# A change to a kernel

A Trainium2 kernel in Tile. Each change is traced through the code before it is run; then its result is given, and at the end why.

## The inputs

From the reference program:

~~~python
D_MODEL = 1024
BATCH = 1
SEQ = 512
DEPTH = 2
HEAD_DIM = 64
N_SLOTS = D_MODEL // HEAD_DIM
SB_HEADS = N_SLOTS // 2
SB_WIDTH = SB_HEADS * HEAD_DIM
DIFF_HEADS = N_SLOTS // 4
DIFF_VDIM = 2 * HEAD_DIM
DIFF_WIDTH = DIFF_HEADS * DIFF_VDIM
DIFF_QK_WIDTH = DIFF_HEADS * 2 * HEAD_DIM
EVEN_IN = 3 * SB_WIDTH + 2 * DIFF_QK_WIDTH + DIFF_WIDTH
DIL_HEADS = N_SLOTS
ODD_IN = 3 * DIL_HEADS * HEAD_DIM
DIL_BRANCHES = ((128, 1), (512, 4), (2048, 16))
W_MAX = 2048
Q_BLOCK = 128
NUM_BUCKETS = 32
MAX_DISTANCE = 128
D_FF = 4 * D_MODEL
PLE_DIM = 256
N_EVEN = (DEPTH + 1) // 2
N_ODD = DEPTH // 2
NORM_EPS = 1e-6
SUBLN_EPS = 1e-5
NEG = -1e30
kernel_name = "hybrid_stickbreak_diff_dilated_trunk"
_drawn_inputs = setup_inputs
def setup_inputs(seed: int = 0) -> dict:
    key = jax.random.key(seed)
    ks = jax.random.split(key, 24)
    nrm = jax.random.normal
    f32 = jnp.float32
    D = D_MODEL
    return {
        "x": nrm(ks[0], (BATCH, SEQ, D), f32),
        "p": nrm(ks[1], (DEPTH, BATCH, SEQ, PLE_DIM), f32),
        "t5_table": 0.5 * nrm(ks[2], (NUM_BUCKETS, N_SLOTS), f32),
        "w_in_even": nrm(ks[3], (N_EVEN, D, EVEN_IN), f32) * D ** -0.5,
        "w_out_even": nrm(ks[4], (N_EVEN, SB_WIDTH + DIFF_WIDTH, D), f32) * (SB_WIDTH + DIFF_WIDTH) ** -0.5,
        "lambda_q1": 0.1 * nrm(ks[5], (N_EVEN, HEAD_DIM), f32),
        "lambda_k1": 0.1 * nrm(ks[6], (N_EVEN, HEAD_DIM), f32),
        "lambda_q2": 0.1 * nrm(ks[7], (N_EVEN, HEAD_DIM), f32),
        "lambda_k2": 0.1 * nrm(ks[8], (N_EVEN, HEAD_DIM), f32),
        "subln_g": 1.0 + 0.02 * nrm(ks[9], (N_EVEN, DIFF_VDIM), f32),
        "w_in_odd": nrm(ks[10], (N_ODD, D, ODD_IN), f32) * D ** -0.5,
        "w_out_odd": nrm(ks[11], (N_ODD, DIL_HEADS * HEAD_DIM, D), f32) * (DIL_HEADS * HEAD_DIM) ** -0.5,
        "norm_mix_g": 1.0 + 0.02 * nrm(ks[12], (DEPTH, D), f32),
        "norm_mlp_g": 1.0 + 0.02 * nrm(ks[13], (DEPTH, D), f32),
        "w_mlp_up": nrm(ks[14], (DEPTH, D, D_FF), f32) * D ** -0.5,
        "w_mlp_down": nrm(ks[15], (DEPTH, D_FF, D), f32) * D_FF ** -0.5,
        "norm_ple_g": 1.0 + 0.02 * nrm(ks[16], (DEPTH, D), f32),
        "w_ple_gate": nrm(ks[17], (DEPTH, D, D), f32) * D ** -0.5,
        "w_ple_proj": nrm(ks[18], (DEPTH, PLE_DIM, D), f32) * PLE_DIM ** -0.5,
        "final_norm_g": 1.0 + 0.02 * nrm(ks[19], (D,), f32),
    }
def setup_inputs(seed=0):
    import zlib
    import numpy as np
    out = dict(_drawn_inputs(seed))
    spreads = {}
    factors = {'lambda_q1': 8.0,
     'lambda_k2': 2.956,
     'subln_g': 5.209,
     'norm_mix_g': 2.82,
     'norm_mlp_g': 2.744,
     'norm_ple_g': 8.0,
     'final_norm_g': 2.841}
    for name, (base, spread) in spreads.items():
        noise = np.random.default_rng([zlib.crc32(name.encode()), seed]).standard_normal(out[name].shape)
        drawn = base * np.exp(spread * noise) if base else spread * noise
        out[name] = __import__('jax').numpy.asarray(drawn.astype(out[name].dtype))
    for name, factor in factors.items():
        out[name] = (out[name] * factor).astype(out[name].dtype)
    return out
~~~

## The kernel

This version passes the check below. Parts that the changes do not touch are left out, as marked.

~~~python
import math
from contextlib import ExitStack
from itertools import chain
import numpy as np
import concourse.bass as bass
import concourse.tile as tile
from concourse import mybir
from concourse.masks import make_identity
from concourse._compat import with_exitstack
F32 = mybir.dt.float32
F32R = mybir.dt.float32r
I32 = mybir.dt.int32
AF = mybir.ActivationFunctionType
ALU = mybir.AluOpType
AX = mybir.AxisListType
P = 128
D = 1024
S = 512
KT = D // P
QT = S // P
HD = 64
FF = 4 * D
PLE = 256
DEPTH = 2
NORM_EPS = 1e-6
SUBLN_EPS = 1e-5
LAMBDA_INIT = 0.8 - 0.6 * math.exp(-0.3 * 0)
BIG = 1e30
UL = 640
LOAD = (3, 1)
SHIFT = 96
COMBINE = ((0,), (1,), (2, 3), ())
WARM = 10
PVLAG = 2
GROUPS = ((2, 3, 0, 1), (0, 1, 2, 3))
SEVEN = {(1, 0), (1, 1), (1, 2), (2, 0), (2, 1), (2, 2), (3, 0), (3, 1)}
def _bucket(dist):
    n = np.maximum(dist, 0)
    nf = np.maximum(n, 1).astype(np.float32)
    large = 16 + (np.log(nf / np.float32(16)) / np.float32(math.log(8.0)) * np.float32(16)).astype(np.int32)
    return np.where(n < 16, n, np.minimum(large, 31))
# ... lines 42 to 61 left out
):
    nc = tc.nc
    uid = [0]
    def nm(s):
        uid[0] += 1
        return f"{s}_{uid[0]}"
    cpool = ctx.enter_context(tc.tile_pool(name="cpool", bufs=1))
    dpool = ctx.enter_context(tc.tile_pool(name="dpool", bufs=1, space=bass.MemoryType.DRAM))
    wpool = ctx.enter_context(tc.tile_pool(name="wpool", bufs=2))
    apool = ctx.enter_context(tc.tile_pool(name="apool", bufs=8))
    spool = ctx.enter_context(tc.tile_pool(name="spool", bufs=8))
    psum = ctx.enter_context(tc.tile_pool(name="psum", bufs=2, space=bass.MemoryType.PSUM))
    def const(shape, name, dtype=F32):
        return cpool.tile(shape, dtype, tag=name, name=name)
    T_BUFS = {"rs0": 1, "rs1": 1, "e": 5, "tmp": 1, "tmp2": 3}
    mix = []
    def t2k(tag, pool=None, dtype=F32):
        return (pool or (mix[0] if tag in ("tmp", "tmp2") else spool)).tile([P, S], dtype, tag=tag, name=nm(tag), bufs=T_BUFS.get(tag, 2))
    def col(name="c"):
        return mix[1].tile([P, 6], F32, tag="col", name=nm(name), bufs=10)
    PS_BUFS = {"mm": 2, "sc": 2, "tp": 2, "pv": 2}
    def ps(tag):
        return psum.tile([P, S], F32, tag=tag, name=nm(tag), bufs=PS_BUFS[tag])
    wide = ["mm", "mm", "sc", "sc", "tp", "tp", "pv", "pv"]
    wide_i = [0]
    def ps_wide():
        t = ps(wide[wide_i[0] % 8])
        wide_i[0] += 1
        return t
    lo_eng = [nc.gpsimd]
    def wload(src):
        raw = wpool.tile([P, src.shape[-1]], F32, tag="raw", name=nm("raw"), bufs=2)
        load[:] = [nc.sync.dma_start(raw, src).ins]
        return raw
    load = []
    def wsplit(raw, i, nk, n, pool=None):
        bufs = 4
        hi = (pool or wpool).tile([P, nk, n], F32R, tag="wh", name=nm("wh"), bufs=bufs)
        lo = (pool or wpool).tile([P, nk, n], F32R, tag="wl", name=nm("wl"), bufs=bufs)
# ... lines 101 to 111 left out
    def block(src, nk, n):
        raw = wload(src)
        return [wsplit(raw, i, nk, n) for i in range(src.shape[-1] // (nk * n))]
    warm_end = []
    def mm3(acc, lh, ll, rh, rl, start, stop, again=False):
        mm = nc.tensor.matmul(acc, lh, rh, start=start, stop=False, skip_group_check=again)
        if warm_end:
            order(mm.ins, warm_end.pop())
        nc.tensor.matmul(acc, lh, rl, start=False, stop=False, skip_group_check=again)
        return mm.ins, nc.tensor.matmul(acc, ll, rh, start=False, stop=stop, skip_group_check=again).ins
    def lin(acc, wh, wl, ahl, k0, nk, start=True, stop=True):
        for k in range(nk):
            ah, al = ahl[k0 + k]
            mm3(acc, wh[:, k], wl[:, k], ah, al, start and k == 0, stop and k == nk - 1)
    def lin_units(accs, ws, ahl, k0, nk, outer):
        pairs = [(i, k) for k in range(nk) for i in range(len(accs))] if outer else \
            [(i, k) for i in range(len(accs)) for k in range(nk)]
        for i, k in pairs:
            ah, al = ahl[k0 + k]
            mm3(accs[i], ws[i][0][:, k], ws[i][1][:, k], ah, al, k == 0, k == nk - 1)
            yield 2.0
    def run(units):
        for _ in units:
            pass
    LEAD = 8.0
    def interleave(units, total, steps):
        spent, at = -LEAD, 0
        for cost in units:
            spent += cost
            while at < len(steps) and at * (total - LEAD) < spent * len(steps):
                steps[at]()
                at += 1
        for step in steps[at:]:
            step()
    last_split, last_lo = [], []
    def split_tile(src, scale=None, bufs=8, behind=()):
        hi = apool.tile([P, S], F32R, tag="hi", name=nm("hi"), bufs=bufs)
        lo = apool.tile([P, S], F32R, tag="lo", name=nm("lo"), bufs=bufs)
        if scale is None:
            a = nc.scalar.activation(hi, src, AF.Copy)
            b = nc.vector.tensor_tensor(lo, src, hi.bitcast(F32), op=ALU.subtract)
            for later, earlier in zip((a, b), behind):
                order(later.ins, earlier)
        else:
            last_split[:] = [nc.scalar.activation(hi, src, AF.Copy, scale=scale).ins]
            last_lo[:] = [nc.vector.scalar_tensor_tensor(lo, src, scale, hi.bitcast(F32), op0=ALU.mult, op1=ALU.subtract).ins]
        return hi, lo
# ... lines 159 to 168 left out
    nc.vector.memset(eps_s, SUBLN_EPS)
    def rsqrt(y, t, mean, eps, eps_t, scale=1.0, tables=None):
        ln = nc.scalar.activation(y, mean, AF.Ln, bias=eps_t, scale=scale)
        if tables is not None:
            order(ln.ins, tables)
        ex = nc.scalar.activation(y, y, AF.Exp, scale=-0.5)
        nc.vector.tensor_tensor(t, y, y, op=ALU.mult)
        nc.vector.scalar_tensor_tensor(t, mean, eps / scale, t, op0=ALU.add, op1=ALU.mult)
        root[:] = [ex.ins, nc.vector.scalar_tensor_tensor(y, t, 3.0 / scale, y, op0=ALU.subtract, op1=ALU.mult).ins]
    root = []
    def use_tables(after):
        ins = nc.scalar.preload_act_table_set("natural_log_exp_and_others").ins
        for a in after:
            order(ins, a)
        return ins
    def order(later, earlier):
        tc.add_manual_dep(
            later, earlier.name,
            mybir.DependencyInfo(mybir.DependencyClass.NoSync, mybir.DependencyReason.DATA),
            reason="activation tables")
    late_add, gate = [], []
    class Norm:
        def __init__(self, kind, layer):
            self.kind, self.layer, self.hl, self.acc, self.adds = kind, layer, {}, None, []
        def done(self, k, stats=True, dma=None, defer=None):
            self.hl[k] = split_tile(h[k], gcol(self.kind, self.layer, k))
            if stats:
                self.stats(k, dma=dma, defer=defer)
        def stats(self, k, after=(), dma=None, defer=None):
            sq = dma if dma is not None and self.acc is not None else t2k("e" if self.acc else f"rs{(self.kind + self.layer) % 2}")
            act = nc.scalar.activation(sq, h[k], AF.Square)
# ... lines 200 to 210 left out
            else:
                add = nc.vector.tensor_tensor(self.acc, self.acc, sq, op=ALU.add)
                self.adds.append(add.ins)
                for a in late_add:
                    order(add.ins, a)
        def finish(self, tables=None, tag="tp"):
            mp = ps(tag)
            hi, lo = t2k("e", dtype=F32R), t2k("e", dtype=F32R)
            nc.scalar.activation(hi, self.acc, AF.Copy)
            nc.vector.tensor_tensor(lo, self.acc, hi.bitcast(F32), op=ALU.subtract)
            nc.tensor.matmul(mp, ones_r, hi, start=True, stop=False)
            nc.tensor.matmul(mp, ones_r, lo, start=False, stop=True)
            rsqrt(self.acc, t2k("e"), mp, NORM_EPS, eps_n, tables=tables)
            return self.acc
        def parts(self):
            return [self.hl[k] for k in range(KT)]
    def newton(y, x, t):
        nc.vector.tensor_tensor(t, y, y, op=ALU.mult)
        nc.vector.scalar_tensor_tensor(t, t, -0.5, x, op0=ALU.mult, op1=ALU.mult)
        nc.vector.scalar_tensor_tensor(y, t, 1.5, y, op0=ALU.add, op1=ALU.mult)
    def rsqrt_cols(dst, x, t):
        nc.vector.tensor_scalar(dst.bitcast(I32), x.bitcast(I32), 1, None, op0=ALU.arith_shift_right)
        nc.vector.tensor_scalar(
            dst.bitcast(I32), dst.bitcast(I32), -1, 0x5F3759DF, op0=ALU.mult, op1=ALU.add)
        for _ in range(3):
            newton(dst, x, t)
    def tok_cols(rstd):
        rp = ps("tp")
        for t in range(QT):
            nc.tensor.transpose(rp[:, t * P:(t + 1) * P], rstd[:, t * P:(t + 1) * P], ident)
        rc = mix[1].tile([P, QT], F32, tag="rcol", name=nm("rcol"), bufs=2)
        nc.vector.tensor_scalar(rc, rp.rearrange("p (t c) -> p t c", c=P)[:, :, 0], -0.5, None, op0=ALU.mult)
        return rc
    hall = const([P, KT, S], "h")
    h = [hall[:, k] for k in range(KT)]
    def gcol(kind, layer, k):
        j = 16 * kind + 8 * layer + k
        return gcols[:, j:j + 1]
# ... lines 249 to 256 left out
    raw0 = wpool.tile([P, 2 * KT * P], F32, tag="raw", name=nm("raw"), bufs=2)
    raw0v = raw0.rearrange("p (i k c) -> p i k c", i=2, k=KT)
    src0 = w_in[0, 0].rearrange("p (i k c) -> p i k c", i=2, k=KT)
    blk0 = [tuple(wpool.tile([P, KT, P], F32R, tag=t, name=nm(t), bufs=4) for t in ("wh", "wl")) for _ in range(2)]
# ... lines 261 to 273 left out
    urow = dpool.tile([2, 16, UL], F32, tag="urow", name="urow")
    def prepare():
        a, b, c, d = (mix[0].tile([P, S], F32, tag="bias", name=nm("prep"), bufs=4) for _ in range(4))
# ... lines 277 to 286 left out
        for c0, src, offm in ((0, a[0:32], (b[0:16], c[0:16])),
                              (512, d[0:32, 0:128], (d[0:16, 128:256], d[0:16, 256:384]))):
            up = ps("pv" if c0 == 0 else "tp")[0:16, 0:src.shape[-1]]
            nc.tensor.matmul(up, d[0:32, 384:400], src, start=True, stop=True)
            for l in range(2):
                nc.vector.scalar_tensor_tensor(offm[l], up, -1.0, offm[l], op0=ALU.mult, op1=ALU.add)
# ... lines 293 to 296 left out
        nc.vector.tensor_tensor(neglam, lsum[:, 1:2], lsum[:, 0:1], op=ALU.subtract)
        nc.vector.tensor_scalar(neglam, neglam, -LAMBDA_INIT, None, op0=ALU.add)
        nc.vector.tensor_scalar(gsub, gcols[:, 48:49], -0.5 * (D // P) * (1.0 - LAMBDA_INIT), None, op0=ALU.mult)
    pjd = dpool.tile([DEPTH, KT, P, S], F32, tag="pjd", name="pjd")
    def ple_units(layer):
        raw = wpool.tile([P, 2 * KT * P], F32, tag="raw", name=nm("raw"), bufs=2)
        nc.sync.dma_start(raw[:, 0:2 * S].rearrange("p (k c) -> p k c", k=2), pT[layer].rearrange("k p c -> p k c"))
        ph, pl = wsplit(raw, 0, 2, S)
        raw = wload(w_proj[layer])
        for c in range(2):
            wh, wl = wsplit(raw, c, 2, 512)
            for i in range(4):
# ... lines 309 to 316 left out
                t = mix[0].tile([P, S], F32, tag="bias", name=nm("pjt"), bufs=4) if i % 2 else t2k("tmp2")
                nc.scalar.activation(t, acc, AF.Copy)
                nc.sync.dma_start(pjd[layer, 4 * c + i], t)
                while late_copies and i == 3:
                    late_copies.pop()()
    late_copies = []
    KLB = 2
    kl_i = [0]
    def mixer(layer, norm, nxt):
        st = ExitStack()
        mpool = st.enter_context(tc.tile_pool(name=f"mpool{layer}", bufs=2))
        small = st.enter_context(tc.tile_pool(name=f"small{layer}", bufs=2))
        mix[:] = [mpool, small]
        klz = [[mpool.tile([P, S], F32R, tag=f"klz{s}{x}", name=nm("klz"), bufs=1) for x in range(KLB)]
# ... lines 331 to 334 left out
        NSLOT = 13
        pth = [mpool.tile([P, NSLOT, P], F32R, tag=f"pth{i}", name=nm("pth"), bufs=1) for i in range(2)]
        ptl = [mpool.tile([P, NSLOT, P], F32R, tag=f"ptl{i}", name=nm("ptl"), bufs=1) for i in range(2)]
# ... lines 338 to 340 left out
        keep = [] if layer else [small.tile([P, S + 8], F32, tag=f"keep{x}", name=nm("keep"), bufs=1) for x in range(2)]
        keep_i = [0]
        if keep:
            diag = mpool.tile([P, S], F32, tag="diag", name=nm("diag"), bufs=1)
# ... lines 345 to 350 left out
        def statistics():
            if not layer:
                for k in range(KT):
                    norm.stats(k, last_split)
            stat["rstd"] = norm.finish(use_tables(sig_tail) if layer else None)
        nblk = [0]
        def next_block():
            nblk[0] += 1
            return w_in[layer, nblk[0] - 1]
        first = []
        lead_in = ["sc", "sc", "mm", "mm", "pv", "tp"]
        oT = [mpool.tile([P, S], F32, tag=f"o{k}", name=nm("o"), bufs=1) for k in range(KT)]
        def project(g, cur):
            kind = "dil" if layer else ("sb" if g < 2 else "diff")
            start = not first
            first.append(g)
            v = mpool.tile([P, QT, 512], F32R, tag="v", name=nm("v"), bufs=2)
            def values():
                raw = wload(next_block())
                banks = [ps(lead_in.pop(0)) if start else ps("mm") for _ in range(QT // 2)]
                accs = [b[:, c:c + 256] for b in banks for c in (0, 256)]
                for half in range(2):
                    wh, wl = wsplit(raw, half, 4, 256)
                    if half and "rcol" not in stat:
                        stat["rcol"] = tok_cols(stat["rstd"])
                    for t in range(QT):
# ... lines 377 to 384 left out
            def evacuate_values(t0, accs):
                made = []
                for t, acc in enumerate(accs, t0):
# ... lines 388 to 390 left out
                    else:
                        src = acc.rearrange("p (a c) -> p a c", a=4)
                        vv = v[:, t, :].rearrange("p (a b c) -> p a b c", a=4, b=2)
                        vh, vl = vv[:, :, 0, :], vv[:, :, 1, :]
                    nc.scalar.activation(vh, src, AF.Copy, scale=sc)
                    made.append((vl, src, sc, vh))
                for vl, src, sc, vh in made:
                    nc.vector.scalar_tensor_tensor(vl, src, sc, vh.bitcast(F32), op0=ALU.mult, op1=ALU.subtract)
            heads = []
            def queries_keys():
                qscale = -0.5 * HD ** -0.5 if kind == "sb" else 0.5 * HD ** -0.5
                qk, waiting = [], []
                for isq in (True, False):
                    src = next_block()
                    lo_eng[0] = nc.vector if start else nc.gpsimd
# ... lines 406 to 408 left out
                    if start and isq:
                        yield from lin_units(accs, blk, ahl, 0, KT, True)
                        waiting = accs
                        continue
                    if start and not layer:
                        prepare()
                    for i, acc in enumerate(accs):
                        yield from lin_units([acc], [blk[i]], ahl, 0, KT, False)
                        if waiting:
                            statistics()
                            for x, held in enumerate(waiting):
                                evacuate(True, x, held, qk, qscale)
                            waiting = []
                        evacuate(isq, i, acc, qk, qscale)
            def evacuate(isq, i, acc, qk, qscale):
                rstd = stat["rstd"]
                late = not isq and i and layer == 0 and g in groups[2:]
                f = t2k("tmp") if late else acc
                nc.vector.scalar_tensor_tensor(f, acc, qscale if isq else -0.5, rstd, op0=ALU.mult, op1=ALU.mult)
                ends = [(slice(0, 64), slice(64, 128)), (slice(64, 128), slice(0, 64))]
                if isq:
                    qq = [mpool.tile([P, S], F32R, tag="qq", name=nm("qq"), bufs=5) for _ in ends]
                    for q, (a, b) in zip(qq, ends):
                        nc.scalar.activation(q[a], f[a], AF.Copy)
                    for q, (a, b) in zip(qq, ends):
                        nc.vector.tensor_tensor(q[b], f[a], q[a].bitcast(F32), op=ALU.subtract)
# ... lines 435 to 437 left out
                khs = [mpool.tile([P, S], F32R, tag="kh", name=nm("kh"), bufs=5) for _ in ends]
                kl_i[0] += 1
                def copies(which):
                    for s in which:
                        a, b = ends[s]
                        nc.scalar.activation(khs[s][a], f[a], AF.Copy)
                        nc.scalar.activation(khs[s][b], f[a], AF.Copy)
                    for s in which:
                        a = ends[s][0]
                        nc.vector.tensor_tensor(kls[s][a], f[a], khs[s][a].bitcast(F32), op=ALU.subtract)
# ... lines 448 to 461 left out
        def scores(hd, i):
            q, kh, kl = hd
            n = max(256, P * (i + 1))
            sp = ps("sc")
            qs = slice(i * P, (i + 1) * P)
            nc.tensor.matmul(sp[:, 0:n], q[:, qs], kh[:, 0:n], start=True, stop=False)
            nc.tensor.matmul(sp[:, 0:n], q[:, qs], kl[:, 0:n], start=False, stop=True)
            return sp
        def load_bias(slot):
            bt = mpool.tile([P, S], F32, tag="bias", name=nm("bias"), bufs=4)
            src = bass.AP(tensor=urow.tensor, offset=urow.offset + (layer * 16 + slot) * UL + 1, ap=[[1, P], [1, S]])
            nc.sync.dma_start(bt, src)
            return bt
        def soft(hd, bt, i, mn, s):
            n = P * (i + 1)
            sp = scores(hd, i)
            e = t2k("e")
            nc.vector.tensor_tensor_reduce(
                e[:, 0:n], sp[:, 0:n], bt[:, 0:n][:, ::-1], op0=ALU.add, op1=ALU.min,
                scale=1.0, scalar=3e38, accum_out=mn)
            nc.scalar.activation(e[:, 0:n], e[:, 0:n], AF.Exp, scale=-1.0, bias=mn, accum_out=s)
            return e
        def transpose(e, i):
            tp = ps("tp")
            for j in range(i + 1):
                nc.tensor.transpose(tp[:, j * P:(j + 1) * P], e[:, j * P:(j + 1) * P], ident)
            return tp
        def transposed(tp, i, pt):
            n = P * (i + 1)
            src = tp[:, 0:n].rearrange("p (j c) -> p j c", c=P)
            dh = pth[pt][:, i:i + 3 * i + 1:3, :]
            dl = ptl[pt][:, i:i + 3 * i + 1:3, :]
            a = nc.scalar.activation(dh, src, AF.Copy)
            evicts[:] = [a.ins, nc.vector.tensor_tensor(dl, src, dh.bitcast(F32), op=ALU.subtract).ins]
        evicts = []
        def pv(parts):
            op = ps("pv")
            nmm = len(parts) * QT
            c = 0
            for j in range(QT):
                s0, q0 = (11, 256) if j == 3 else (4 * j, P * j)
                for stat, pt in parts:
                    mov = pt[:, s0:3 * j + 4, :].rearrange("p a b -> p (a b)")
                    nc.tensor.matmul(op[:, q0:S], stat(j), mov, start=c == 0, stop=c == nmm - 1)
                    c += 1
            return op
        def attend(g, kind, v, heads):
            LAG = 3
# ... lines 510 to 513 left out
            def weights(x, i, evict):
# ... lines 515 to 529 left out
                if kind == "dil":
# ... lines 531 to 536 left out
                    nc.vector.reciprocal(r, s)
                    nc.scalar.activation(e[:, 0:n], e[:, 0:n], AF.Copy, scale=r)
                    return e
                evict()
                sp = scores(heads[x], i)
                e = t2k("e")
                kp = keep[keep_i[0] % len(keep)]
                keep_i[0] += 1
                kn = kp[:, S - n:S]
                nc.scalar.activation(e[:, 0:n], sp[:, 0:n], AF.Sigmoid)
                sg = nc.scalar.activation(kn, sp[:, 0:n], AF.Sigmoid, scale=-1.0)
                sig_tail[:] = [sg.ins]
                kr = kn[:, ::-1]
# ... lines 550 to 552 left out
            def combine(x):
                hi, lo = pth[pts[x]], ptl[pts[x]]
                if kind == "diff":
# ... lines 556 to 558 left out
                    o = oT[2 * g + x]
                    nc.scalar.activation(o, op, AF.Copy)
                    hi, rs, lo = t2k("tmp2", dtype=F32R), t2k("tmp2"), t2k("tmp2", dtype=F32R)
                    nc.scalar.activation(rs, op, AF.Square)
                    nc.scalar.activation(hi, rs, AF.Copy)
                    nc.vector.tensor_tensor(lo, rs, hi.bitcast(F32), op=ALU.subtract)
                    squares[x] = hi, rs, lo
                    return
                vs = lambda j: v[:, j, P * x:P * x + P]
# ... lines 568 to 570 left out
                o = oT[2 * g + x // 2]
                nc.scalar.activation(o[a], op[b], AF.Copy)
                nc.vector.tensor_tensor(o[a], op[a], o[a], op=ALU.add)
            def subnorm(x):
                o = oT[2 * g + x]
                hi, rs, lo = squares.pop(x)
                mp = ps("pv")
                nc.tensor.matmul(mp, ones_r, hi, start=True, stop=False)
                nc.tensor.matmul(mp, ones_r, lo, start=False, stop=True)
                rsqrt(rs, t2k("tmp2"), mp, SUBLN_EPS, eps_s, scale=float(D // P))
                nc.vector.scalar_tensor_tensor(o, o, gsub, rs, op0=ALU.mult, op1=ALU.mult)
            def step(n):
                m = n - LAG
                evict = lambda: None
                if 0 <= m < QT * nh:
                    tp = transpose(ready.pop(m), m % QT)
# ... lines 587 to 599 left out
        tiles = [2 * g + d for g in groups for d in range(2)]
        ohl = []
        def spread(units, every):
            for x, cost in enumerate(units):
                if x % every == 0 and len(ohl) < 6:
                    ohl.append(split_tile(oT[tiles[len(ohl)]]))
                yield cost
        def out_first(behind=()):
            for c in range(4):
                blk = block(w_outa[layer, c], 6, P)
                accs = [ps("mm") for _ in range(2)]
                for k, i in [(k, i) for k in range(6) for i in range(2)] if c == 0 else \
                        [(k, i) for i in range(2) for k in range(6)]:
                    if k == len(ohl):
                        ohl.append(split_tile(oT[tiles[k]], behind=behind if k else ()))
                    mm3(accs[i], blk[i][0][:, k], blk[i][1][:, k], *ohl[k], k == 0, k == 5)
                    yield 2.0
                    if k == 5:
                        nc.vector.tensor_tensor(h[2 * c + i], h[2 * c + i], accs[i], op=ALU.add)
# ... lines 619 to 640 left out
    HW = S // 2
    T1, B11, T3, B21, B22, T2, T4 = range(7)
    A22, A11, A21, A12 = range(4)
    part_d = dpool.tile([DEPTH, QT, P, D], F32, tag="part", name="part")
    def mlp(layer, fpool, norm, nxt):
        ahl = norm.parts()
        rstd, hidden, combos, nat, low, high = [], {}, [], [], [], []
        NCH = 4
        def quarter(dtype=F32):
            return fpool.tile([P, 2, S], dtype, tag="q", name=nm("q"), bufs=3)
        def differences(u):
            nc.vector.tensor_tensor(u[:, 0], u[:, 0], u[:, 1], op=ALU.subtract)
            nc.vector.tensor_tensor(u[:, 1], u[:, 3], u[:, 1], op=ALU.subtract)
            nc.vector.scalar_tensor_tensor(u[:, 3], u[:, 0], -1.0, u[:, 3], op0=ALU.mult, op1=ALU.subtract)
            nc.vector.scalar_tensor_tensor(u[:, 2], u[:, 3], -1.0, u[:, 2], op0=ALU.mult, op1=ALU.subtract)
        def combine_inputs(m):
            u = quarter().rearrange("p a c -> p (a c)").rearrange("p (a c) -> p a c", a=4)
            for j in range(2):
                k = 2 * m + j
                nc.scalar.activation(
                    u[:, 2 * j:2 * j + 2].rearrange("p a c -> p (a c)"), h[k], AF.Copy, scale=gcol(1, layer, k))
            differences(u)
            hi, lo = (fpool.tile([P, SHIFT * (not m and t == "th") + 4 * HW], F32R, tag=f"{t}{m}", name=nm(t), bufs=1)[:, -4 * HW:]
                      .rearrange("p (a c) -> p a c", a=4) for t in ("th", "tl"))
            nc.scalar.activation(hi, u, AF.Copy)
            nc.vector.tensor_tensor(lo, u, hi.bitcast(F32), op=ALU.subtract)
            (h0, l0), (h1, l1) = ahl[2 * m], ahl[2 * m + 1]
            left, right = slice(0, HW), slice(HW, S)
            combos.append({T1: (hi[:, 0], lo[:, 0]), T3: (hi[:, 1], lo[:, 1]), T4: (hi[:, 2], lo[:, 2]), T2: (hi[:, 3], lo[:, 3]),
                           B11: (h0[:, left], l0[:, left]), B21: (h1[:, left], l1[:, left]), B22: (h1[:, right], l1[:, right])})
        def split(src, pair=None):
            hi, lo = pair or [wpool.tile([P, 2, S], F32R, tag=t, name=nm(t), bufs=4) for t in ("wh", "wl")]
            high[:] = [nc.scalar.activation(hi, src, AF.Copy).ins]
            low[:] = [nc.vector.tensor_tensor(lo, src, hi.bitcast(F32), op=ALU.subtract).ins]
            return hi, lo
        def up_products(ch, c, u):
            rv = wload(w_up[layer, 4 * ch + c]).rearrange("p (s c) -> p s c", s=4)
            s13, s24, one = quarter(), quarter(), quarter(F32R)
            nc.vector.tensor_tensor(s13, rv[:, A22:A11 + 1], rv[:, A21:A21 + 1].to_broadcast([P, 2, S]), op=ALU.add)
            nc.vector.tensor_tensor(s24[:, 0], s13[:, 0], rv[:, A11], op=ALU.add)
            nc.vector.tensor_tensor(s24[:, 1], s24[:, 0], rv[:, A12], op=ALU.add)
            w41 = split(rv[:, A22:A11 + 1])
            w2 = split(rv[:, A12:A12 + 1], (one[:, 0:1], one[:, 1:2]))
            for a in last_snap:
                order(high[0], a)
            last_snap.clear()
            w24 = split(s24)
            w13 = split(s13)
            run0, first, second = (ps_wide()[:, 0:HW] for _ in range(3))
            snaps = [t2k(f"rs{layer % 2}"), t2k("e")]
            def product(acc, w, x, t, start, stop):
                for k in range(4):
                    cols = slice(k * P, k * P + P)
                    mm3(acc, w[0][:, x, cols], w[1][:, x, cols], *combos[k][t], start and k == 0, stop and k == 3, again=not start)
            def snap(x, acc):
                t = snaps[x // 2][:, (x % 2) * HW:(x % 2) * HW + HW]
                nc.scalar.activation(t, acc, AF.Copy)
                return t
            left, right = rstd[0][:, 0:HW], rstd[0][:, HW:S]
            product(run0, w41, 1, B11, True, True)
            s1 = snap(0, run0)
            product(first, w2, 0, B21, True, True)
            product(run0, w24, 0, T2, False, True)
            s2 = snap(1, run0)
            nc.vector.tensor_tensor(u[:, B11], first, s1, op=ALU.add)
            product(second, w13, 0, T1, True, True)
            r5 = snap(2, second)
            product(run0, w13, 1, T3, False, True)
            s3 = snap(3, run0)
            product(second, w24, 1, B22, False, True)
            nc.vector.tensor_tensor(u[:, B22], s3, r5, op=ALU.add)
            nc.vector.scalar_tensor_tensor(u[:, B22], u[:, B22], 0.0, right, op0=ALU.min, op1=ALU.mult)
            nc.vector.tensor_tensor(u[:, T3], second, s2, op=ALU.add)
            top, bottom = (u[:, x:x + 2].rearrange("p a c -> p (a c)") for x in (B11, B21))
            chain = [nc.vector.scalar_tensor_tensor(top, top, 0.0, rstd[0], op0=ALU.max, op1=ALU.mult).ins]
            chain.append(nc.scalar.activation(top, top, AF.Square, scale=0.5).ins)
            product(run0, w41, 0, T4, False, True)
            chain.append(nc.vector.scalar_tensor_tensor(u[:, B21], run0, 0.0, left, op0=ALU.min, op1=ALU.mult).ins)
            chain.append(nc.scalar.activation(bottom, bottom, AF.Square, scale=0.5).ins)
            return chain
        def up(ch, c):
            if (ch, c) not in SEVEN:
                blk = block(w_up[layer, 4 * ch + c], KT, P)
                accs = [ps_wide() for _ in range(2)]
                run(lin_units(accs, blk, ahl, 0, KT, ch == 0 and c == 0))
                if not rstd:
                    rstd.append(norm.finish(use_tables(sig_tail) if layer == 0 else None))
            uh, ul = (fpool.tile([P, 7, HW], F32R, tag=t, name=nm(t), bufs=4) for t in ("uh", "ul"))
            u = fpool.tile([P, 7, HW], F32, tag="u", name=nm("u"), bufs=1)
            if (ch, c) in SEVEN:
                chain = up_products(ch, c, u)
            else:
                chain = []
                for i, acc in enumerate(accs):
                    ui = u[:, B11 + 2 * i:B11 + 2 * i + 2].rearrange("p a c -> p (a c)")
                    chain.append(nc.vector.scalar_tensor_tensor(ui, acc, 0.0, rstd[0], op0=ALU.max, op1=ALU.mult).ins)
                    chain.append(nc.scalar.activation(ui, ui, AF.Square, scale=0.5).ins)
            nc.vector.tensor_tensor(
                u[:, T1:T3 + 1:2], u[:, B11:B22 + 1:3], u[:, T3:T3 + 1].to_broadcast([P, 2, HW]), op=ALU.subtract)
            nc.vector.scalar_tensor_tensor(
                u[:, T2], u[:, T1], -1.0, u[:, B22], op0=ALU.mult, op1=ALU.subtract)
            t4 = nc.vector.scalar_tensor_tensor(
                u[:, T4], u[:, T2], -1.0, u[:, B21], op0=ALU.mult, op1=ALU.subtract)
            for x in (slice(0, 3), slice(3, 7)) if (ch, c) == (0, 3) else (slice(0, 7),):
                nc.scalar.activation(uh[:, x], u[:, x], AF.Copy)
                part = nc.vector.tensor_tensor(ul[:, x], u[:, x], uh[:, x].bitcast(F32), op=ALU.subtract)
            hidden[ch, c] = (uh, ul, part.ins, chain[0], chain[3], t4.ins)
        def load_parts():
            for t in range(QT):
                x = fpool.tile([P, D], F32, tag=f"tl{t}", name=nm("nat"), bufs=1)
                order(nc.sync.dma_start(x, part_d[layer, t]).ins, load[0])
                nat.append(x)
        def add_state(t):
            for i in range(2):
                tp = ps_wide()
                for k in range(4):
                    nc.tensor.transpose(tp[:, k * P:k * P + P], h[4 * i + k][:, t * P:t * P + P], ident)
                x = nat[t][:, i * S:i * S + S]
                nc.vector.tensor_tensor(x, x, tp, op=ALU.add)
        def turn(i, t, banks):
            for k in range(4):
                x, y = (t, k) if layer < DEPTH - 1 else (k, t)
                nc.tensor.transpose(banks[x][:, y * P:y * P + P], nat[t][:, i * S + k * P:i * S + k * P + P], ident)
            if layer < DEPTH - 1:
                to = hall[:, 4 * i:4 * i + 4, t * P:t * P + P]
                nc.vector.tensor_tensor(to, to, banks[t].rearrange("p (k c) -> p k c", k=4), op=ALU.add)
        def turned(i, banks):
            for k in range(4):
                if layer < DEPTH - 1:
                    nxt.done(4 * i + k)
                else:
                    nxt.hl[4 * i + k] = split_tile(banks[k], gcol(2, layer, 4 * i + k))
        def squares(i, t):
            nc.scalar.activation(t2k("e"), nat[t][:, i * S:i * S + S], AF.Square, accum_out=ssq[0][:, i, t:t + 1])
        ssq, last_snap = [], []
        def down(ch):
            first, last = ch == 0, ch == NCH - 1
            src = w_down[layer, ch].rearrange("p (b s a c) -> p b s a c", b=2, s=4, a=2)
            raws = [wpool.tile([P, 2 * KT * P], F32, tag="raw", name=nm("raw"), bufs=2).rearrange("p (s a c) -> p s a c", s=2, a=2)
                    for _ in range(2)]
            wts = [{A22: raws[0][:, 0], A21: raws[0][:, 1], A11: raws[1][:, 0], A12: raws[1][:, 1]},
                   {a: quarter() for a in (A11, A22, A21)}]
            def fetch(b, a):
                load[:] = [nc.sync.dma_start(wts[b][a], src[:, b, a]).ins]
            for b in range(2):
                for a in (A22, A21, A11):
                    fetch(b, a)
            fetch(0, A12)
            parts, banks = {}, {}
            adding = {} if first else dict(accum_op=ALU.add)
            def take(b, a, key):
                parts[key, b] = split(wts[b][a])
            def put(b, a, c):
                return nc.vector.tensor_tensor(wts[b][a], wts[b][a], wts[b][c], op=ALU.add).ins
            def product(key, b, t, bank, tag=None, rows=False):
                start = bank not in banks
                if start:
                    banks[bank] = [ps(tag) if last else ps_wide() for _ in range(2)]
                wh, wl = parts[key, b]
                pairs = [(m, x) for x in range(2) for m in range(2)] if rows else [(m, x) for m in range(2) for x in range(2)]
                for m, x in pairs:
                    uh, ul = hidden[ch, 2 * b + m][:2]
                    tk = slice(x * P, x * P + P)
                    mm3(banks[bank][x], uh[:, t, tk], ul[:, t, tk], wh[:, m], wl[:, m], start and m == 0, b == 1 and m == 1,
                        again=key in "637")
            def collect(bank, i, js, sign, add=True):
                for x in range(2):
                    e = t2k("e")
                    nc.scalar.activation(e, banks[bank][x], AF.Copy, scale=sign)
                    for j in js:
                        to = nat[2 * j + x][:, i * S:i * S + S] if last else part_d[layer, 2 * j + x, :, i * S:i * S + S]
                        (nc.gpsimd if add else nc.sync).dma_start(to, e, **(dict(accum_op=ALU.add) if add else {}))
            def settle(bank, i, js, op=ALU.add):
                for j in js:
                    for x in range(2):
                        to = nat[2 * j + x][:, i * S:i * S + S]
                        nc.vector.tensor_tensor(to, to, banks[bank][x], op=op)
                        if layer == DEPTH - 1:
                            squares(i, 2 * j + x)
            after = hidden[ch, 3][2]
            take(0, A22, "4")
            take(0, A11, "1")
            put(0, A22, A21)
            take(0, A22, "5")
            if first:
                take(0, A12, "2")
            take(1, A11, "1")
            take(1, A22, "4")
            product("4", 0, T4, "4", "mm")
            product("1", 0, B11, "0", "tp")
            product("5", 0, T1, "2", "sc")
            if first:
                product("2", 0, B21, "1", "mm")
            s2a = put(0, A22, A11)
            if first:
                order(s2a, hidden[ch, 3][5])
            take(0, A22, "6")
            product("1", 1, B11, "0")
            collect("0", 0, (0,), 1.0, ch > 0)
            order(put(1, A22, A21), after)
            take(1, A22, "5")
            if first:
                after = low[0]
            product("4", 1, T4, "4")
            if last:
                settle("4", 1, (0,), ALU.subtract)
            s2b = put(1, A22, A11)
            if not first:
                take(0, A12, "2")
            take(1, A22, "6")
            product("6", 0, T2, "0")
            order(put(1, A21, A11), s2b)
            wts[1][A12] = quarter()
            fetch(1, A12)
            order(put(0, A21, A11), after)
            product("5", 1, T1, "2")
            if last:
                settle("2", 1, (1,), ALU.subtract)
            product("6", 1, T2, "0")
            if first or last:
                collect("0", 0, (1,), 1.0, last)
            else:
                held = fpool.tile([P, 7, HW], F32, tag="u", name=nm("held"), bufs=1)[:, 0:4].rearrange("p (x a) c -> p x (a c)", x=2)
                for x in range(2):
                    nc.scalar.activation(held[:, x], banks["0"][x], AF.Copy)
            take(0, A21, "7")
            if not first:
                product("2", 0, B21, "1", "mm")
            take(1, A21, "7")
            product("7", 0, T3, "0")
            take(1, A12, "2")
            product("7", 1, T3, "0")
            if last:
                settle("0", 1, (0, 1), ALU.subtract)
            else:
                u3 = [t2k("e") for _ in range(2)]
                for e, acc in zip(u3, banks["0"]):
                    last_snap[:] = [nc.scalar.activation(e, acc, AF.Copy).ins]
                for j, bank in ((1, "2"), (0, "4")):
                    for x in range(2):
                        e = t2k("e") if j else u3[x]
                        nc.vector.scalar_tensor_tensor(e, banks[bank][x], -1.0, u3[x], op0=ALU.mult, op1=ALU.subtract)
                        (nc.sync if first else nc.gpsimd).dma_start(part_d[layer, 2 * j + x, :, S:D], e, **adding)
            s4a = put(0, A22, A12)
            order(s4a, s2b)
            take(0, A22, "3")
            product("2", 1, B21, "1")
            if last:
                settle("1", 0, (0,))
                right = [ps(t) for t in ("pv", "pv", "tp", "tp")]
                for t in range(2):
                    turn(1, t, right)
            else:
                collect("1", 0, (0,), 1.0)
            put(1, A22, A12)
            take(1, A22, "3")
            product("3", 0, B22, "2")
            if last:
                for t in range(2, QT):
                    turn(1, t, right)
                turned(1, right)
                raw = wload(w_gate[layer, 0])
                n = (4, 256) if layer < DEPTH - 1 else (2, S)
                gate.append(wsplit(raw, 0, *n))
                gate.append(wsplit(raw, 1, *n))
            product("3", 1, B22, "2", rows=last)
            if first:
                collect("2", 0, (1,), 1.0)
            elif not last:
                for x in range(2):
                    e = t2k("e")
                    nc.vector.tensor_tensor(e, held[:, x], banks["2"][x], op=ALU.add)
                    nc.gpsimd.dma_start(part_d[layer, 2 + x, :, 0:S], e, accum_op=ALU.add)
            if not last:
                return
            left = [ps(t) for t in (("mm", "mm", "pv", "pv") if layer < DEPTH - 1 else ("mm", "mm", "pv", "pv"))]
            for t in range(2):
                turn(0, t, left)
            def rest():
                settle("2", 0, (1,))
                for t in range(2, QT):
                    turn(0, t, left)
                turned(0, left)
            return rest
        for ch in range(NCH):
            for c in range(4):
                up(ch, c)
                if ch == 0:
                    for m in COMBINE[c]:
                        combine_inputs(m)
                if (ch, c) == LOAD:
                    load_parts()
                if layer == DEPTH - 1 and ch == NCH - 1 and c in (1, 2):
                    for t in range(2):
                        add_state(2 * c - 2 + t)
            if ch == NCH - 1:
                pj = []
                for x in range(4):
                    t = fpool.tile([P, 2, S], F32, tag=f"th{x}", name=nm("pj"), bufs=1)
                    for y in range(2):
                        pj.append(t[:, y])
                if layer == DEPTH - 1:
                    gb = fpool.tile([P, 7, HW], F32, tag="u", name=nm("gb"), bufs=1).rearrange("p a c -> p (a c)")[:, 0:D]
                    ssq.append(fpool.tile([P, 2, QT], F32, tag="ssqn", name=nm("ssqn"), bufs=1))
            rest = down(ch)
        for x, t in enumerate(pj):
            nc.sync.dma_start(t, pjd[layer, x])
# ... lines 948 to 952 left out
    def ple_t(layer, norm, nxt, pj, rest, quarter):
        ahl = norm.hl
        accs = [[ps(t) for _ in range(2)] for t in ("tp", "sc")]
        def contract(c, half, blk):
            wh, wl = blk
            for i, acc in enumerate(accs[c]):
                for k in range(4):
                    ah, al = ahl[4 - 4 * half + k]
                    cols = slice(i * P, i * P + P)
                    mm3(acc, wh[:, k, cols], wl[:, k, cols], ah, al, half == 0 and k == 0, half == 1 and k == 3)
        def close(c, rstd):
            for i, acc in enumerate(accs[c]):
                k = 2 * c + i
                gt = quarter()[:, 0]
                nc.vector.tensor_tensor(gt, acc, rstd, op=ALU.mult)
                sg = nc.scalar.activation(gt, gt, AF.Sigmoid, scale=-0.5)
                sig_tail[:] = [sg.ins]
                nc.vector.tensor_tensor(gt, gt, pj[k], op=ALU.mult)
                nc.vector.tensor_tensor(h[k], h[k], gt, op=ALU.add)
                nxt.done(k)
# ... lines 973 to 975 left out
        raw = wload(w_gate[layer, 1])
# ... lines 977 to 991 left out
    def ple_final(layer, fpool, norm, pj, rest, quarter, hk, gb, ssqn):
        ahl = norm.hl
        ssq = [fpool.tile([P, 3], F32, tag=f"ssq{t}", name=nm("ssq"), bufs=1) for t in range(QT)]
        scaled = []
        def finish(t, r, left, right):
            scaled[:] = [nc.scalar.activation(hk[t][:, 0:512], hk[t][:, 0:512], AF.Copy, scale=r).ins]
            nc.vector.scalar_tensor_tensor(
                hk[t][:, 512:1024], hk[t][:, 512:1024], r, gb[:, 512:1024], op0=ALU.mult, op1=ALU.mult)
            if right is None:
                left.dma_start(out[0, t * P:(t + 1) * P, :], hk[t])
            else:
                left.dma_start(out[0, t * P:(t + 1) * P, 0:512], hk[t][:, 0:512])
                right.dma_start(out[0, t * P:(t + 1) * P, 512:1024], hk[t][:, 512:1024])
        def spare(src):
            hi, lo = (fpool.tile([P, 7, HW], F32R, tag=t, name=nm(t), bufs=4)[:, 0:4].rearrange("p a c -> p (a c)")
                      .rearrange("p (a c) -> p a c", a=2) for t in ("uh", "ul"))
            src = src.rearrange("p (a c) -> p a c", a=2)
            nc.scalar.activation(hi, src, AF.Copy)
            nc.vector.tensor_tensor(lo, src, hi.bitcast(F32), op=ALU.subtract)
            return hi, lo
        tags = iter(["tp", "tp", "sc", "sc", "mm", "mm", "pv", "pv", "tp"])
        rcol = []
        for c in range(2):
# ... lines 1015 to 1021 left out
            def contract(t, b, i):
                tk = slice(t * P, (t + 1) * P)
                c0, n = parts[t][i]
                wh, wl = gw[b]
                for k in range(2):
                    ah, al = ahl[(2 * b + k + 4) % KT]
                    mm3(accs[t][i][:, 0:n], ah[:, tk], al[:, tk], wh[:, k, c0:c0 + n], wl[:, k, c0:c0 + n],
                        b == 0 and k == 0, b == 3 and k == 1)
            if c == 0:
# ... lines 1031 to 1035 left out
                mean, rc, w = (fpool.tile([P, QT], F32, tag=f"rc{x}", name=nm("rc"), bufs=1) for x in range(3))
# ... lines 1037 to 1039 left out
            for t in range(QT):
                last = c == 1 and t == QT - 1
                for i, (c0, n) in enumerate(parts[t]):
# ... lines 1043 to 1046 left out
                    hs = hk[t][:, 512 * c + c0:512 * c + c0 + n]
                    sg = nc.scalar.activation(gt, accs[t][i][:, 0:n], AF.Sigmoid, scale=rc[:, t:t + 1])
                    if scaled and (t <= QT - 2 or i == len(parts[t]) - 1):
                        order(scaled.pop(), sg.ins)
                    nc.vector.tensor_tensor(gt, gt, pj[4 * c + t][:, c0:c0 + n], op=ALU.mult)
                    ad = nc.vector.tensor_tensor(hs, hs, gt, op=ALU.add)
                    sq = ssq[t][:, c + i:c + i + 1]
                    if last:
                        nc.vector.tensor_tensor_reduce(
                            gt, hs, hs, op0=ALU.mult, op1=ALU.add, scale=1.0, scalar=0.0, accum_out=sq)
                    else:
                        nc.scalar.activation(gt, hs, AF.Square, accum_out=sq)
# ... lines 1059 to 1061 left out
                m, r, w = (fpool.tile([P, 1], F32, tag="fin", name=nm("fin"), bufs=6) for _ in range(3))
# ... lines 1063 to 1065 left out
                small.tensor_scalar(m, m, 1.0 / D, NORM_EPS, op0=ALU.mult, op1=ALU.add)
                if not last:
                    rsqrt_cols(r, m, w)
                    finish(t, r, nc.sync, nc.sync)
        tables = use_tables([sg.ins])
        ln = nc.scalar.activation(r, sq[:, 2:3], AF.Ln, scale=1.0 / D, bias=m)
        order(ln.ins, tables)
        nc.scalar.activation(r, r, AF.Exp, scale=-0.5)
        nc.vector.scalar_tensor_tensor(m, sq[:, 2:3], 1.0 / D, m, op0=ALU.mult, op1=ALU.add)
        newton(r, m, w)
        finish(QT - 1, r, nc.scalar, nc.sync)
    sig_tail, ahead = [], [blk0]
    for layer in range(DEPTH):
# ... lines 1079 to 1081 left out
        with tc.tile_pool(name=f"fpool{layer}", bufs=1) as fpool:
# ... lines 1083 to 1089 left out
def _pack(w, rows, c0, n, subs, split_rows=False):
    t = np.stack([w[r * P:(r + 1) * P, c0:c0 + n] for r in rows], axis=1)
    if split_rows:
        t = t.reshape(P, subs, len(rows) // subs, n)
    else:
        t = t.reshape(P, len(rows), subs, n // subs).transpose(0, 2, 1, 3)
    return t.reshape(P, -1)
def _pack4(w, r0, c0):
    t = w[r0 * P:(r0 + 8) * P, c0:c0 + 2 * P].reshape(4, 2, P, 2, P)
    return np.stack([t[:, j, :, i].transpose(1, 0, 2) for i, j in ((1, 1), (0, 0), (1, 0), (0, 1))], axis=1).reshape(P, -1)
def _pack_down(w, r0):
    t = w[r0 * P:(r0 + 8) * P].reshape(2, 2, 2, P, 2, S)
    return np.stack([t[:, :, j, :, i].transpose(2, 0, 1, 3) for i, j in ((1, 1), (0, 0), (1, 0), (0, 1))], axis=2).reshape(P, -1)
def _feeds(a):
    tiles = [[2 * g + d for g in gs for d in range(2)] for gs in GROUPS]
# ... lines 1105 to 1107 left out
    for layer, w in enumerate((a["w_in_even"][0], a["w_in_odd"][0])):
        blocks = []
        for j, g in enumerate(GROUPS[layer]):
# ... lines 1111 to 1116 left out
            qk = [_pack(w, all8, c, 256, 2) for c in (q, k)]
            vv = [_pack(w, all8, v, 256, 2, True)]
            blocks += vv + qk if j else qk + vv
        w_in.append(blocks)
# ... lines 1121 to 1125 left out
    feeds = {
# ... lines 1127 to 1134 left out
        "w_up": np.array([[_pack4(up[l], 0, 256 * c) if divmod(c, 4) in SEVEN else _pack(up[l], all8, 256 * c, 256, 2)
                           for c in range(16)] for l in layers]),
        "w_down": np.array([[_pack_down(down[l], 8 * ch) for ch in range(4)] for l in layers]),
        "w_gate": np.array([[np.concatenate([_pack(gate[0], hf, 256 * c, 256, 1) for c, hf in pairs], axis=1) for pairs in (
            ((0, halves[0]), (1, halves[0])), ((0, halves[1]), (1, halves[1])),
            ((2, halves[0]), (2, halves[1])), ((3, halves[0]), (3, halves[1])))],
                            [_pack(gate[1], hf, 512 * c, 512, 2, True) for c in range(2) for hf in halves]]),
        "w_proj": np.array([_pack(proj[l], range(2), 0, D, 2) for l in layers]),
        "final_norm_g": a["final_norm_g"],
# ... lines 1144 to 1147 left out
_OUTS = [((1, S, D), "float32")]
def kernel(**inputs):
# ... lines 1150 to 1154 left out
    for name, a in _feeds({n: np.asarray(v) for n, v in inputs.items()}).items():
        arrays[f"in_{name}_dram"] = a
        args.append(nc.dram_tensor(f"in_{name}_dram", a.shape, mybir.dt.from_np(a.dtype), kind="ExternalInput").ap())
    for i, (shape, dtype) in enumerate(_OUTS):
        dt = mybir.dt.from_np(np.dtype(dtype))
        args.append(nc.dram_tensor(f"out_{i}_dram", shape, dt, kind="ExternalOutput").ap())
# ... lines 1161 to 1165 left out
~~~

## The check

Each version is built for the chip and then run in the instruction-level simulator with its race detector on. The run must end, and the outputs must be finite and agree with the reference within bounds. A version can fail by a data race, a semaphore race, a deadlock, NaN or inf, wrong values, a read of memory that it has not written, or a refusal by the build. The simulator fills memory that was never written with NaN and refuses most reads of bytes that still belong to an earlier tile. Tile gives a tile its slot at its first write; tiles of one tag take their slots in the order in which the code first writes them, while other ready work may be reordered; a deadlock over slots is found when the kernel is built. The race detector takes semaphore waits and drains, with what follows from them, as order. Queue order serves between TensorE's matmuls and transposes, except in the row-tile case below; on another engine it does not order a compute instruction's write after an earlier compute instruction's read, whatever the distance. It also counts as data races, when nothing orders them, two engines on one PSUM bank and 32-partition quadrant, reads included; two matmuls from different row tiles of one tiling mode into one bank and quadrant; and two Pool instructions in which different Q7 cores both read or both write the same 16 partitions, the cores being counted from each operand's start partition. A wait on an engine's compute instruction covers its earlier compute instructions. Most reads of SBUF or PSUM bytes last written under another tensor's name are refused, padding included.

## Change 1, to the kernel above

~~~diff
--- before.py
+++ after.py
@@ -687,7 +687,7 @@
             w24 = split(s24)
             w13 = split(s13)
             run0, first, second = (ps_wide()[:, 0:HW] for _ in range(3))
-            snaps = [t2k(f"rs{layer % 2}"), t2k("e")]
+            snaps = [t2k(f"rs{layer % 2}"), one[:, 1].bitcast(F32)]
             def product(acc, w, x, t, start, stop):
                 for k in range(4):
                     cols = slice(k * P, k * P + P)
@@ -803,10 +803,12 @@
                     tk = slice(x * P, x * P + P)
                     mm3(banks[bank][x], uh[:, t, tk], ul[:, t, tk], wh[:, m], wl[:, m], start and m == 0, b == 1 and m == 1,
                         again=key in "637")
-            def collect(bank, i, js, sign, add=True):
+            def collect(bank, i, js, sign, add=True, behind=None):
                 for x in range(2):
                     e = t2k("e")
-                    nc.scalar.activation(e, banks[bank][x], AF.Copy, scale=sign)
+                    a = nc.scalar.activation(e, banks[bank][x], AF.Copy, scale=sign)
+                    if behind is not None:
+                        order(a.ins, behind)
                     for j in js:
                         to = nat[2 * j + x][:, i * S:i * S + S] if last else part_d[layer, 2 * j + x, :, i * S:i * S + S]
                         (nc.gpsimd if add else nc.sync).dma_start(to, e, **(dict(accum_op=ALU.add) if add else {}))
@@ -836,15 +838,17 @@
                 order(s2a, hidden[ch, 3][5])
             take(0, A22, "6")
             product("1", 1, B11, "0")
-            collect("0", 0, (0,), 1.0, ch > 0)
             order(put(1, A22, A21), after)
+            low6 = low[0]
             take(1, A22, "5")
+            collect("0", 0, (0,), 1.0, ch > 0, high[0])
             if first:
                 after = low[0]
             product("4", 1, T4, "4")
             if last:
                 settle("4", 1, (0,), ALU.subtract)
             s2b = put(1, A22, A11)
+            order(low6, s2b)
             if not first:
                 take(0, A12, "2")
             take(1, A22, "6")
~~~

### Trace

1. The hunks, in order.
 - `snaps`: the second snapshot buffer becomes `one[:, 1].bitcast(F32)`, half of a "q" tile in `fpool`, instead of an "e" tile.
 - `collect`: gains `behind`, and each ACT copy may get `order(a.ins, behind)`.
 - `down`: the first `collect` moves below `take(1, A22, "5")` and passes `high[0]`. `low6 = low[0]` is saved before that take.
 - `down`: `order(low6, s2b)` is added after `s2b = put(1, A22, A11)`.

2. Does the new snapshot overwrite live data? `w2 = split(rv[:, A12:A12 + 1], (one[:, 0:1], one[:, 1:2]))` puts the lo half of A12 in `one[:, 1]`. Its only reader is `product(first, w2, 0, B21, True, True)`. `snap(2, second)` writes columns 0..255 and `snap(3, run0)` columns 256..511, both later in the code. It is the same tile, so the write-after-read of ACT behind TensorE is tracked. Each half is written before `nc.vector.tensor_tensor(u[:, B22], s3, r5, ...)` reads it. Shape [P, 512] fp32 fits the 2 KiB half, and ACT writing SBUF is legal.

3. Slots of "q": `bufs=3` holds `s13`, `s24` and `one`. `one` now lives until the `u[:, B22]` add. That add needs the T1 and T3 products, which use `w13`, already split from `s13`. Nothing there needs the next unit's "q" tile, so the longer life closes no cycle. One "e" tile fewer per unit only relaxes that tag.

4. Does the moved `collect` still read the right partial sum? Bank "0" receives products "1" with b=0 and b=1. The next write is `product("6", 0, T2, "0")`, which still comes after the collect. Between them stands `product("4", 1, T4, "4")`, on another bank. The snapshot value is unchanged.

5. Can `order(a.ins, high[0])` stall? `high[0]` is the hi copy of `take(1, A22, "5")`. For ch 1 the "wh" tiles in `down` are 4/0, 1/0, 5/0, 1/1, 4/1, 6/0, 5/1 (key/b). The seventh needs three of four slots back, freed by products "4", "1" and "5" with b=0, all before the collect and independent of it. For ch 0 it is the eighth, and the fourth release comes from product "2" with b=0. That edge closes.

6. Which instruction is `low6`? `split` sets `low[:]` to its DVE subtract. The last take before the save is `take(0, A22, "6")`; the `put` between them does not touch `low`. So `low6` is the first write of the "wl" tile for 6/0, number 6 in ch 1.

7. What must precede `s2b`? It is `tensor_tensor(wts[1][A22], wts[1][A22], wts[1][A11])`. `take(1, A22, "5")` reads `wts[1][A22]` in both its ACT copy and its DVE subtract. The write-after-read dependency puts `s2b` after both, thus after the first write of "wl" tile number 7.

8. Which way does the new edge point? `order(later, earlier)` calls `tc.add_manual_dep(later, earlier.name, ...)`, so `order(low6, s2b)` makes `low6` wait for `s2b`, though `s2b` is traced later. An edge to a later-traced instruction is not itself faulty: `order(scaled.pop(), sg.ins)` also holds an instruction behind one traced after it. The question is whether this one fits the slot order.

9. Both lo tiles have tag "wl" in `wpool`. Tiles of one tag are first written in code order, so number 7 is first written after number 6. Chain in ch 1: lo of 5/1 waits for its turn after `low6`; `low6` waits for `s2b` by the new edge; `s2b` waits for lo of 5/1 by the read of `wts[1][A22]`. That is a closed ring of three. Does a free slot break it? No: the block is the turn, not the count of four.

10. Does ch 0 escape? There the tiles are 4/0, 1/0, 5/0, 2/0, 1/1, 4/1, 6/0, 5/1. Again 6/0 is immediately before 5/1, and the edge is unconditional. ch 3 has the same order as ch 1. The ring forms in the first `down(0)` of layer 0. The pair allocation is in `split`, fully printed; the left-out `wsplit` plays no part.

11. Could the scheduler's freedom to reorder ready work avoid it? `low6` is not ready until `s2b` is done, and no instruction of the ring can become ready first.

12. Weighing: the snapshot alias and the moved collect hold. The edge from `low6` to `s2b` contradicts the first-write order of "wl" on every schedule, before any data could race. The forecast is a deadlock over slots, found when the kernel is built.

Verdict before the run: it deadlocks (chance of passing: 4 in 100).

### Result

The version deadlocked.

~~~text
DeadlockException: Deadlock detected!
Tile pj_938_5492 (needed by I-5847, InstDMACopy from kernel.py::951) is waiting for a slot of tag 'th0' of pool 'fpool0' (bufs=1); all of that tag's slots are held by th_557_3031.
Tile pj_939_5493 (needed by I-5849, InstDMACopy from kernel.py::951) is waiting for a slot of tag 'th1' of pool 'fpool0' (bufs=1); all of that tag's slots are held by th_570_3114.
Tile pj_940_5494 (needed by I-5851, InstDMACopy from kernel.py::951) is waiting for a slot of tag 'th2' of pool 'fpool0' (bufs=1); all of that tag's slots are held by th_583_3197.
Tile pj_941_5495 (needed by I-5853, InstDMACopy from kernel.py::951) is waiting for a slot of tag 'th3' of pool 'fpool0' (bufs=1); all of that tag's slots are held by th_586_3208.
Tile q_631_3437 (needed by I-3438, InstDMACopy from kernel.py::784) is waiting for a slot of tag 'q' of pool 'fpool0' (bufs=3); all of that tag's slots are held by q_600_3288, q_601_3289, q_602_3290.
Tile raw_655_3581 (needed by I-3582, InstDMACopy from kernel.py::94) is waiting for a slot of tag 'raw' of pool 'wpool' (bufs=2); all of that tag's slots are held by raw_598_3286, raw_599_3287.
If the tiles on a line above must be live at the same time, raise bufs= for their tag or give some of them another tag.
  line 1165, in kernel: with _tile.TileContext(nc) as tc:
~~~

## Trying a fix

Steps 9 and 10 already found this: `low6`, the lo of 5/1 and `s2b` form the ring. In the first `down(0)`, q_600 to q_602 are `wts[1]`, and q_631 is its later A12 tile. It waits because A11 (q_600) is still needed by `s2b`. The added edge must end at an add ahead of the lo of 5/1.

~~~diff
--- before.py
+++ after.py
@@ -839,6 +839,7 @@
             take(0, A22, "6")
             product("1", 1, B11, "0")
-            order(put(1, A22, A21), after)
-            low6 = low[0]
+            s5b = put(1, A22, A21)
+            order(s5b, after)
+            order(low[0], s5b)
             take(1, A22, "5")
             collect("0", 0, (0,), 1.0, ch > 0, high[0])
@@ -849,5 +850,4 @@
                 settle("4", 1, (0,), ALU.subtract)
             s2b = put(1, A22, A11)
-            order(low6, s2b)
             if not first:
                 take(0, A12, "2")
~~~

The lo of 6/0 now yields to `put(1, A22, A21)`. That add waits for the reads of `wts[1][A22]` by take 4/1, whose lo tile comes before 6/0 in "wl" order, and for `hidden[ch, 3][2]`; neither needs the held subtract. The ring is open, and the first-half split still stands behind a second-half add. What remains is a second fault in the moved `collect` or the aliased snapshot. Both trace as sound, so passing is likely. Chance of passing: 88 in 100.

The patched version was refused by the build.

~~~text
DOES NOT COMPILE: [INTERNAL_ERROR] [NCC_INLA001] Unhandled exception with message: === BIR verification failed ===
Reason: Instruction output is consumed by FP32r matmult I-3620 but is not rounded to FP32r
Instruction: I-3658
Opcode: Activation
Instruction Source: (Activation: I-3658)Source Kernel "kernel:"File "kernel.py",line 697
Output index: 0
Argument AP:
Access Pattern: [[1024,128],[1,256]]
Offset: 512
Memory Location: {q_658_3585}@SB<0,190976>(128x4096)#Internal DebugInfo: <q_658_3585||[128, 2, 512]>
[cut]
~~~

### A second try, on top of the first

The deadlock is gone; the build now shows a fault that it hid, in the `snaps` line of change 1. After raw_655, unit (1, 0) makes q_656 (`s13`), q_657 (`s24`) and q_658 (`one`). I-3658 writes 256 elements at offset 512 of q_658, with row length 1024: `snap(2, second)` through `one[:, 1].bitcast(F32)`. The same tile feeds FP32r matmuls in `product(first, w2, 0, B21, True, True)`, evidently I-3620's group. The message is cut, but its reason is whole: the output is not rounded to FP32r, although it comes after those reads. A repair can use a "q" half that no matmul reads. Writing F32R would satisfy the build but round the snapshot. `s24` is plain F32, read only by `split(s24)` and the adds, so `s24[:, 1]` serves, for `snap(3, run0)` too.

~~~diff
--- before.py
+++ after.py
@@ -688,5 +688,5 @@
             w13 = split(s13)
             run0, first, second = (ps_wide()[:, 0:HW] for _ in range(3))
-            snaps = [t2k(f"rs{layer % 2}"), one[:, 1].bitcast(F32)]
+            snaps = [t2k(f"rs{layer % 2}"), s24[:, 1]]
             def product(acc, w, x, t, start, stop):
                 for k in range(4):
~~~

The snapshot lands in an F32 tile whose matmul copies live apart in "wh" and "wl", so no FP32r matmul reads it. Both reads by `split(s24)` come first in the code and are tracked. `s24` now lives until the `u[:, B22]` add, which needs no later "q" tile, so three slots suffice and no space is added. A race or wrong value behind the refusal remains possible, since no version with change 1 has yet been simulated. Chance of passing: 90 in 100.

The patched version passed the check.

The pass confirms that the ring is gone and that the build accepts the snapshot in `s24[:, 1]`; the patched version was not run on a chip. The patch cures both faults but gives up holding `low6` behind `s2b`, and the snapshot in `one`. The first try says "The added edge must end at an add ahead of the lo of 5/1"; taking 6/0 after `s2b`, behind 5/1 in "wl" order, would open the ring too. No run tested the moved `collect` alone.

## Why change 1 failed

The deciding rule is the checker's stated one, that tiles of one tag are first written in code order, together with the write-after-read of `wts[1][A22]` in the code. Before the change no edge held the subtract of 6/0 behind anything traced later, so it was free to take its turn.

The second rule comes from the build's message: an Activation output that the build counts as consumed by an FP32r matmul must be rounded to FP32r. The refused write comes after the matmuls that read `one` in the code, so the order did not excuse it. It also lies on bytes that those matmuls read. The "e" snapshot was an F32 tile of its own, which no matmul read.

On a chip. The build stops while the instructions are being ordered, so no program exists and nothing reaches a chip.

The trace in hindsight. Step 9 decided it, joining the edge direction of step 8, the read of `wts[1][A22]` in step 7 and the code order of "wl" tiles. Recounted, 6/0 and 5/1 are tiles 6 and 7 in ch 1, and 7 and 8 in ch 0. Step 10 placed the first ring in `down(0)` of layer 0. The patched version still has the moved `collect` behind `high[0]`, with 5/1 at the same place in tag order, which agrees with step 5. Step 2 followed the overlap in time and the size of the snapshot in `one[:, 1]` but not the dtype rule of its tile, so the finding of step 12 that the snapshot alias holds did not survive the build. The ring itself rests on printed lines.

To carry over. When a manual order edge holds a tile's first write behind an instruction traced later, follow what that later instruction waits for. If it needs the first write of a later tile of the same tag, the edge closes a ring however many slots the tag has. When a buffer is reused, check also what its other readers demand of its dtype: here the build refused a plain F32 result on bytes that an FP32r matmul reads, although the write came after the last such read in the code.
